# A change to a kernel

A Trainium2 kernel in raw Bass. Each change is traced through the code before it is run; then its result is given, and at the end why.

## The inputs

From the reference program:

~~~python
D_MODEL = 1024
BATCH = 1
SEQ = 512
DEPTH = 4
N_MIXERS = 3
D_FF = 4 * D_MODEL
Q_BLOCK = 128
ROPE_BASE = 10000.0
EPS = 1e-6
NEG_INF = -1e30
MLA_HEADS = 8
MLA_Q_RANK = 256
MLA_KV_RANK = 128
MLA_NOPE = 128
MLA_ROPE = 64
MLA_V = 128
SB_HEADS = 16
SB_HEAD_DIM = D_MODEL // SB_HEADS
RET_HEADS = 4
RET_KEY_DIM = D_MODEL // RET_HEADS
RET_VAL_DIM = 2 * D_MODEL // RET_HEADS
RET_CHUNK = 128
N_MLA_LAYERS = (DEPTH + 2) // 3
N_SB_LAYERS = (DEPTH + 1) // 3
N_RET_LAYERS = DEPTH // 3
DEPTH_2 = 1
HEAD_DIM = 64
ROPE_DIMS = HEAD_DIM // 4
ROPE_THETA = 500000.0
NORM_EPS = 1e-6
NEG_INF_2 = -1e30
NSA_HEADS = 8
NSA_KV_GROUPS = 2
NSA_Q_PER_KV = NSA_HEADS // NSA_KV_GROUPS
CMP_BLOCK = 32
CMP_STRIDE = 16
CMP_HIDDEN = 256
SLC_BLOCK = 64
SLC_TOPN = 16
FORCE_SCORE = 1e3
WIN = 512
NSA_QBLOCK = 64
DIL_PATTERNS = ((128, 1), (512, 4), (2048, 16))
DIL_GROUPS = len(DIL_PATTERNS)
DIL_HEADS_PER_GROUP = 4
DIL_WIDTH = DIL_HEADS_PER_GROUP * HEAD_DIM
DIL_BLOCK = 128
def setup_inputs(seed=0):
    out = dict(first_inputs(seed))
    for name, value in second_inputs(seed + 1).items():
        if name != "x":
            out[name + "_2"] = value
    return out
def setup_inputs(seed=0):
    import zlib
    import numpy as np
    out = dict(_drawn_inputs(seed))
    spreads = {}
    factors = {'mla_q_norm': 4.087,
     'ret_gn_g': 2.841,
     'norm1_g_2': 5.163,
     'nsa_q_norm_2': 8.0,
     'nsa_k_norm_2': 8.0,
     'cmp_pe_k_2': 8.0,
     'cmp_pe_v_2': 7.553,
     'dil_q_norm_2': 8.0,
     'dil_k_norm_2': 8.0,
     'norm2_g_2': 13.544}
    for name, (base, spread) in spreads.items():
        noise = np.random.default_rng([zlib.crc32(name.encode()), seed]).standard_normal(out[name].shape)
        drawn = base * np.exp(spread * noise) if base else spread * noise
        out[name] = __import__('jax').numpy.asarray(drawn.astype(out[name].dtype))
    for name, factor in factors.items():
        out[name] = (out[name] * factor).astype(out[name].dtype)
    return out
~~~

## The kernel

This version passes the check below. Parts that the changes do not touch are left out, as marked.

~~~python
from collections import Counter, namedtuple
from contextlib import ExitStack
import numpy as np
import concourse.bass as bass
from concourse import mybir
T = 512
D = 1024
P = 128
C = D // P
TB = T // P
FF = 4 * D
LAYERS = 4
# ... lines 13 to 16 left out
AHEAD = 2
LIN_BANKS = 4
MLA_H, MLA_NOPE, MLA_ROPE, MLA_V = 8, 128, 64, 128
SB_H, SB_D = 16, 64
RET_H = 4
NSA_H, NSA_G, HD = 8, 2, 64
# ... lines 23 to 28 left out
BLOCK = 16
SPARSE = 128
# ... lines 31 to 39 left out
ADA_COLS = 1536
ADA_GROUPS = 6 * D // ADA_COLS
ADA_FIRST = 2 * D
# ... lines 43 to 49 left out
UNITS = 18
STATS = 2 * UNITS
ARENA = 52
# ... lines 53 to 64 left out
MAT_WIDTHS = {"ident": P, "rot_mla": P, "rot_nsa": P, "window": P}
PHASE_WIDTHS = {
    "mla": {"causal": T},
    "sb": {"strict": P, "fill_future": P, "suffix": P, "minus_ones": P},
# ... lines 69 to 72 left out
PHASE_OFFSET = {"mla": 2 * T, "ret": 2 * T, "peer": 2 * T}
# ... lines 74 to 80 left out
def head_tiles(what):
    order = head_order()
    return sum(2 if kind == "s" else 1 for kind, _ in order[:order.index(what) + 1])
def due(step, steps, count):
    return range(step * count // steps, (step + 1) * count // steps)
# ... lines 86 to 91 stand in the diff
    f32, f16, i32, u32 = mybir.dt.float32, mybir.dt.float16, mybir.dt.int32, mybir.dt.uint32
    ACT, ALU, AX = mybir.ActivationFunctionType, mybir.AluOpType, mybir.AxisListType
    n_slots = sum(slots_of(s) for s in stages)
    ctx = ExitStack()
    with ctx:
        def sb(name, shape, dt=f32):
            return ctx.enter_context(nc.sbuf_tensor(name, shape, dt))
        def sem(name):
            return ctx.enter_context(nc.semaphore(name))
        x = sb("x", [P, C, T])
        h = sb("h", [P, C, T])
        rows = sb("rows", [P, ARENA + C + 2 + 7, T])
        arena = rows[:, 0:ARENA, :]
        y = rows[:, ARENA:ARENA + C, :]
        rinv = rows[:, ARENA + C, :]
        tmp = rows[:, ARENA + C + 1, :]
        pc = rows[:, ARENA + C + 2:ARENA + C + 9, :].rearrange("p c t -> p (c t)")
        ring = sb("ring", [P, RING, SLOT])
        halves = sb("halves", [P, RING, 2, SLOT], f16)
        lasting = sb("lasting", [P, T + P + VEC_COLS])
# ... lines 112 to 114 left out
        scalars = sb("scalars", [P, 192])
# ... lines 116 to 119 left out
        same = sb("same", [P, 8 * E2_PART], f16)
# ... lines 121 to 126 left out
        ps = ctx.enter_context(nc.psum_tensor("ps", [P, 8, T], f32))
        ident, rot_mla, rot_nsa, window = (mat[:, i, :] for i in range(4))
# ... lines 129 to 134 left out
        arena16 = arena[:, :, :].bitcast(f16).rearrange("p c (a t) -> p c a t", a=2)
# ... lines 136 to 144 left out
        def const(kind, name):
            at = PHASE_OFFSET.get(kind, 0)
            for k, w in PHASE_WIDTHS[kind].items():
                if k == name:
                    return pc[:, at:at + w]
                at += w
            raise KeyError(name)
# ... lines 152 to 156 left out
        s_phase = sem("phase_loaded")
# ... lines 158 to 190 left out
        s_ac = sem("scalar_chain")
# ... lines 192 to 207 left out
        s_pt = sem("probs_transposed")
        s_ptc = sem("probs_copied")
        s_pv = sem("mixed_values")
        s_o = sem("head_out")
        s_oh = sem("head_out_high")
# ... lines 213 to 218 stand in the diff
        s_dec = sem("decayed")
        s_gated = sem("gated")
        s_merge = sem("merged")
        s_gains = sem("head_gains")
        s_stat = sem("head_squares")
# ... lines 224 to 256 left out
        def mla_rows():
            rows = []
            for hd in range(MLA_H):
                half = slice(64 * (hd % 2), 64 * (hd % 2) + 64)
# ... lines 261 to 271 left out
        def nsa_pairs():
            pairs = []
            for j in range(4):
                for qb in range(TB):
                    q = slice(qb * P, qb * P + P)
                    n = (qb + 1) * P
                    for br in range(3):
                        pair = []
                        for g in range(NSA_G):
                            hd = 4 * g + j
                            half = slice(64 * g, 64 * g + 64)
# ... lines 283 to 292 left out
                            pair.append(Row([seg], gates[:, qb, 3 * hd + br:3 * hd + br + 1], ok, j, qb,
                                            br == 0, br == 2, arena16[:, j] if qb == TB - 1 and br == 2 else None,
                                            64 * g, 64))
                        pairs.append(pair)
            return pairs
        def dil_pairs():
            pairs = []
            for c in range(2):
                for qb in range(TB):
                    q = slice(qb * P, qb * P + P)
                    n = (qb + 1) * P
                    pair = []
                    for odd in range(2):
                        half = slice(64 * odd, 64 * odd + 64)
                        segs = []
                        for g in range(DIL_G):
                            at = 256 + 256 * g + 64 * (2 * c + odd)
                            segs.append(Seg([(arena[half, 8 + 4 * g + c, q], arena[half, 10 + 4 * g + c, 0:n])], n,
                                            const("nsa", f"dil{g}")[:, (TB - 1 - qb) * P:T],
                                            [(P, nat(kb)[:, at:at + 64]) for kb in range(qb + 1)]))
                        pair.append(Row(segs, None, None, 4 + c, qb, True, True,
                                        arena16[:, 8 + c] if qb == TB - 1 else None, 64 * odd, 64))
                    pairs.append(pair)
            return pairs
        cmp_k = arena[:, 48, 0:32]
        cmp_v = arena[:, 48, 64:192]
# ... lines 319 to 324 stand in the diff
        unit_rows = list(range(6)) + list(range(8, 20))
        unit_gains = [v("nsa_q")] * 4 + [v("nsa_k", 1), v("nsa_k", 2)]
        for g in range(DIL_G):
            unit_gains += [v("dil_q", g)] * 2 + [v("dil_k", g)] * 2
        part_rows = E2_PART * DENSE // T
        acts = rows[:, 0:2 * part_rows, :].rearrange("p c t -> p (c t)").rearrange("p (e t) -> p e t", t=DENSE)
        acts16 = acts.bitcast(f16).rearrange("p e (b a t) -> p e a b t", a=2, t=BLOCK)
# ... lines 332 to 342 left out
        digits16 = half2[:, 24 * T:25 * T].bitcast(f16).rearrange("p (a n o) -> p a n o", a=2, o=2)
        keys16 = half2[:, 25 * T:25 * T + picked].bitcast(f16).rearrange("p (g c k) -> p g c k", c=2, k=PEER_K)
        iota16_h = half2[:, 16 * T + TB * CANDS:16 * T + TB * CANDS + PEER_K // 2].bitcast(f16)
        match = half2[:, 4 * T:8 * T].bitcast(f16).rearrange("p (n a) -> p n a", a=PEER_K)
# ... lines 347 to 378 left out
        def _(sp):
# ... lines 380 to 383 left out
            def stream(lo, hi, freed=s_used):
                whole = (hi - lo) // RING if lo >= RING else 0
                if whole > 1:
                    with sp.Fori(0, whole) as i:
                        for j in range(RING):
                            sp.wait_ge(freed, i * RING + (lo + j - RING + 1))
                            sp.dma_start(ring[:, (lo + j) % RING, :], wstream[i * RING + (lo + j)])\
                                .then_inc(s_slot[(lo + j) % RING], 16)
# ... lines 392 to 394 left out
            def stream_with_ada(lo, base):
                with sp.Fori(0, ADA_GROUPS) as g:
                    for j in range(C):
                        sp.wait_ge(s_used, g * C + (lo + j - RING + 1))
                        sp.dma_start(ring[:, (lo + j) % RING, :], wstream[g * C + (lo + j)])\
                            .then_inc(s_slot[(lo + j) % RING], 16)
# ... lines 401 to 413 left out
            for n, (kind, layer) in enumerate(stages):
                end = at + slots_of((kind, layer))
# ... lines 416 to 419 left out
                elif kind in PHASE_WIDTHS:
# ... lines 421 to 425 left out
                    lo = PHASE_OFFSET.get(kind, 0)
                    wide = sum(PHASE_WIDTHS[kind].values())
                    sp.dma_start(pc[:, lo:lo + wide], phase[kind]).then_inc(s_phase, 16)
                    if kind in ("mla", "ret"):
                        sp.dma_start(pc[:, 6 * T:7 * T].bitcast(i32), positions.to_broadcast([P, T]))\
                            .then_inc(s_phase, 16)
# ... lines 432 to 451 left out
        def _(pool):
            def weights_low(j, loops=0):
                pool.wait_ge(s_whigh, loops + (j + 1))
                nc.gpsimd.tensor_tensor(halves[:, j % RING, 1, :], ring[:, j % RING, :], halves[:, j % RING, 0, :],
                                        ALU.subtract).then_inc(s_wlow, 1)
# ... lines 457 to 463 left out
            def lows(lo, hi):
                whole = (hi - lo) // RING
                if whole:
                    with pool.Fori(0, whole) as i:
                        for j in range(RING):
                            weights_low(lo + j, i * RING)
                for n in range(lo + whole * RING, hi):
                    weights_low(n)
            done, end, updates = 0, 0, 0
            for n, stage in enumerate(stages):
                if n:
                    lows(done, end + AHEAD)
                squares = y if stage[0] == "peer" else h
                for k in (0, 2):
                    pool.wait_ge(s_xsq, C * n + k + 2)
                    nc.gpsimd.tensor_tensor(squares[:, k, :], squares[:, k, :], squares[:, k + 1, :],
                                            ALU.add).then_inc(s_first_pairs, 1)
# ... lines 481 to 486 stand in the diff
                lows(done, end + AHEAD)
                done = end + AHEAD
                for k in range(POOL_ADDS):
                    pool.wait_ge(s_normed_out, C * updates + k + 1)
# ... lines 491 to 493 left out
            lows(done, first + SPLIT_AHEAD)
# ... lines 495 to 509 left out
            for stretch, count in enumerate(STEPS):
# ... lines 511 to 523 left out
        def _(pe):
# ... lines 525 to 547 left out
            def token_means(squares, place, first, last, done=s_mean):
# ... lines 549 to 551 left out
                if last:
                    mm.then_inc(done, 1)
            def token_norms(place):
                seen["minv"] += 1
                pe.wait_ge(s_minv, seen["minv"])
                for tb in range(TB):
                    mm = nc.tensor.matmul(ps[:, place, tb * P:tb * P + P], mean_inv[:, tb:tb + 1].to_broadcast([P, P]),
                                          ident, start=True, stop=True)
# ... lines 560 to 627 left out
            def row_blocks(rows, places):
# ... lines 629 to 632 left out
                for i in range(len(rows) + lag + 2):
# ... lines 634 to 643 left out
                    if lag <= i < len(rows) + lag:
# ... lines 645 to 647 left out
                        for sg in r.segs:
# ... lines 649 to 651 left out
                            src = probs(places, i - lag)
# ... lines 653 to 658 left out
                    if i >= lag + 2:
                        r = rows[i - lag - 2]
                        gi = group_of.index(r.group)
                        if r.qb == 0 and r.start and gi >= 2:
                            pe.wait_ge(s_o, base_group + gi - 1)
# ... lines 664 to 667 left out
                        todo = [(s, kb, nk, va) for s, sg in enumerate(r.segs) for kb, (nk, va) in enumerate(sg.values)]
# ... lines 669 to 671 left out
                        mm.then_inc(s_pv, 1)
# ... lines 673 to 675 left out
                pe.wait_ge(s_o, seen["group"])
# ... lines 677 to 684 left out
            def first_sums():
# ... lines 686 to 689 left out
                for j in range(2 * C):
                    nc.tensor.matmul(b[:, j:j + 1], ada_sum[:, j * P:j * P + P], ones[:, 0:1], start=(j == 0), stop=False,
                                     skip_group_check=True)
# ... lines 693 to 700 left out
            def mla(layer):
# ... lines 702 to 731 left out
                for tb in range(TB):
                    for half in range(2):
# ... lines 734 to 736 left out
                        mm.then_inc(s_used if tb == TB - 1 and half else s_tile, 1)
# ... lines 738 to 748 left out
                linear([arena16[:, k] for k in range(C)], 8, after=after)
            def ffn(layer, with_ada):
# ... lines 751 to 753 left out
                with pe.Fori(0, FF // P // 8 - 1) as i:
                    for j in range(8):
                        pe.wait_ge(s_evac, i * 8 + (t0 + j - LIN_BANKS + 1))
                        pe.wait_ge(s_wlow, i * 8 + (n0 + j + 1))
                        for k in range(C):
                            mm = split_tile(ps[:, (t0 + j) % LIN_BANKS, :], (n0 + j) % RING,
                                            slice(k * P, k * P + P), h16[:, k], k == 0, k == C - 1)
# ... lines 761 to 767 left out
                    output_norm(m)
                linear([hidden[:, k] for k in range(FF // P)], C, after=after)
            def stick_breaking():
                input_norm(h)
                linear([h16[:, k] for k in range(C)], 16, True)
# ... lines 773 to 819 stand in the diff
                input_norm(h)
                for hd in range(RET_H):
                    linear([h16[:, k] for k in range(C)], 4, hd == 0)
                    linear_tokens(1)
# ... lines 824 to 838 left out
                    for m in range(4):
                        n = seen["rv"]
                        if n >= 2:
                            pe.wait_ge(s_o, seen["group"] - 1)
# ... lines 843 to 847 left out
                        mm.then_inc(s_pv, 1)
# ... lines 849 to 853 left out
            def pair_rows(pairs, places, fill):
# ... lines 855 to 857 left out
                for i in range(n + lag + 1):
# ... lines 859 to 869 left out
                    if lag <= i < n + lag:
                        pair = pairs[i - lag]
                        at = 0
                        for s in range(len(pair[0].segs)):
                            for c, row in enumerate(pair):
# ... lines 875 to 879 left out
                                src = probs(places, 2 * (i - lag) + c)
# ... lines 881 to 887 left out
                    if i >= lag + 1:
                        pair = pairs[i - lag - 1]
                        group = pair[0].group
                        if pair[0].qb == 0 and pair[0].start and group >= 2:
                            pe.wait_ge(s_o, base_group + group - 1 - pairs[0][0].group)
                        seen["ptc"] += 2 * len(pair[0].segs)
                        pe.wait_ge(s_ptc, seen["ptc"])
                        todo = [(s, kb) for s, sg in enumerate(pair[0].segs) for kb in range(len(sg.values))]
# ... lines 896 to 903 left out
                        mm.then_inc(s_pv, 1)
# ... lines 905 to 907 left out
                pe.wait_ge(s_o, seen["group"])
            def nsa():
# ... lines 910 to 919 left out
                def turn(u, src, n):
# ... lines 921 to 929 left out
                    lo = P * (u % UNITS)
# ... lines 931 to 963 left out
                for kind in range(2):
                    for m in range(2):
                        b = bank()
                        for late in range(2):
                            w = slot()
                            src = arena16[:, 44 + 2 * kind + late].rearrange("p a (g c s) -> p a g c s", g=NSA_G, s=8)
# ... lines 970 to 1160 left out
        def _(act):
# ... lines 1162 to 1204 left out
            def mean_roots(place):
                seen["mean"] += 1
                act.wait_ge(s_mean, seen["mean"])
                nc.scalar.activation(mean_root, ps[:, place, 0:TB], ACT.Sqrt, scale=1.0 / D,
                                     bias=epsb[:, 0:1]).then_inc(s_mroot, 1)
# ... lines 1210 to 1213 left out
            def split_input(shift, squares=h, place=IN_NORM[0], first=0, begun=False):
# ... lines 1215 to 1218 left out
                for k in range(C):
                    act.wait_ge(s_scaled, seen["scaled"] + k + 1)
                    if shift is not None:
                        nc.scalar.activation(h16[:, k, 0], y[:, k, :], ACT.Identity,
                                             bias=mod[:, shift + k:shift + k + 1]).then_inc(s_hhigh, 1)
# ... lines 1224 to 1242 left out
            def row_blocks(rows, places):
# ... lines 1244 to 1246 left out
                for i in range(len(rows) + lag + 3):
                    if i < len(rows):
                        r = rows[i]
                        keys = sum(sg.keys for sg in r.segs)
                        buf = probs(places, i)[:, 0:keys]
                        act.wait_ge(s_negmax, base_row + i + 1)
                        nc.scalar.activation(buf, buf, ACT.Exp, scale=q_neg[:, r.qb:r.qb + 1],
                                             bias=row_bias[:, i % 4:i % 4 + 1],
                                             accum_out=small[:, 4 + i % 4:5 + i % 4]).then_inc(s_prob, 1)
                    if lag <= i < len(rows) + lag:
                        r = rows[i - lag]
                        if i - lag >= len(places.turned):
                            act.wait_ge(s_pv, base_pv + i - lag - len(places.turned) + 1)
                        for s, sg in enumerate(r.segs):
# ... lines 1261 to 1264 left out
                            nc.scalar.activation(turned(places, i - lag)[s][0:nk, 0:n], ps[0:nk, 3 + g % 3, 0:n],
                                                 ACT.Copy).then_inc(s_ptc, 1)
                            seen["pt"] += 1
                    if i >= lag + 3 and rows[i - lag - 3].dest is not None:
                        r = rows[i - lag - 3]
                        act.wait_ge(s_pv, base_pv + i - lag - 2)
                        nc.scalar.activation(r.dest[:, 0], ps[r.out_lo:r.out_lo + r.out_n, 6 + gi % 2, :],
                                             ACT.Copy).then_inc(s_oh, 1)
# ... lines 1273 to 1276 left out
            def mla():
# ... lines 1278 to 1289 left out
                nc.scalar.activation(arena[:, 28, :], b, ACT.Copy, scale=1.0 / W_SCALE).then_inc(s_evac, 1)
                for root, place, features in ((kv_root, KV_NORM[0], 128), (q_root, Q_MEANS, 256)):
                    seen["latmean"] += 1
                    act.wait_ge(s_latmean, seen["latmean"])
                    nc.scalar.activation(root, ps[:, place, 0:TB], ACT.Sqrt, scale=1.0 / features,
                                         bias=eps_weighted[:, 0:1]).then_inc(s_latroot, 1)
# ... lines 1296 to 1312 left out
            def ffn(with_ada):
                split_input(3 * C)
                t0, u0, r0, d0 = seen["tile"], seen["used"], seen["relu"], seen["hid"]
                with act.Fori(0, FF // P // 8) as i:
                    for j in range(8):
# ... lines 1318 to 1329 left out
                        nc.scalar.activation(hidden[:, bass.ds(i * 8 + j, 1), 0, :]
                                             .rearrange("p o t -> p (o t)"), relu, ACT.Copy).then_inc(s_hid, 1)
# ... lines 1332 to 1337 left out
                for n in range(FF // P):
                    feed(u0 + n + 1 + AHEAD)
                    if with_ada and n < ADA_PIECES:
# ... lines 1341 to 1343 left out
                        nc.scalar.activation(ada_high[:, n * D:n * D + D], ada_sum[:, n * D:n * D + D], ACT.Copy)\
# ... lines 1345 to 1352 left out
            def stick_breaking():
                split_input(0)
                for m in range(16):
                    weighted(arena[:, m, :], 1, scale=SB_D ** -0.5 if m < 8 else 1.0)
# ... lines 1357 to 1388 stand in the diff
                    use(4)
                t = seen["tile"]
                seen["tile"] += 1
                nc.scalar.activation(dst, ps[:, t % LIN_BANKS, :], ACT.Copy, scale=1.0 / W_SCALE).then_inc(s_evac, 1)
            def retention():
# ... lines 1394 to 1396 left out
                for hd in range(RET_H):
# ... lines 1398 to 1405 left out
                    for m in range(4):
                        seen["pv"] += 1
                        act.wait_ge(s_pv, seen["pv"])
                        b = ps[:, 6 + m % 2, :]
                        square(y[:, 4 + m, :], b)
                        nc.scalar.activation(y[:, m, :], b, ACT.Copy).then_inc(s_o, 1)
# ... lines 1412 to 1414 left out
            def pair_rows(pairs, places, between):
                lag, n = places.lag, len(pairs)
                base_row, base_pv, base_pt = seen["row"], seen["pv"], seen["pt"]
                for i in range(n + lag + 2):
                    between(i)
                    if i < n:
                        for c, row in enumerate(pairs[i]):
                            at = 2 * i + c
                            buf = probs(places, at)[:, 0:sum(sg.keys for sg in row.segs)]
# ... lines 1424 to 1427 left out
                    if lag <= i < n + lag:
                        pair = pairs[i - lag]
                        if 2 * (i - lag) >= len(places.turned):
                            act.wait_ge(s_pv, base_pv + i - lag - len(places.turned) // 2 + 1)
# ... lines 1432 to 1440 left out
                    if i >= lag + 2 and pairs[i - lag - 2][0].dest is not None:
                        row = pairs[i - lag - 2][0]
                        act.wait_ge(s_pv, base_pv + i - lag - 1)
                        nc.scalar.activation(row.dest[:, 0], ps[:, 5 + row.group % 2, :], ACT.Copy).then_inc(s_oh, 1)
                seen["row"] += 2 * n
                seen["pv"] += n
            def nsa():
# ... lines 1448 to 1450 left out
                for m in range(20):
# ... lines 1452 to 1457 left out
                    else:
                        for g in range(NSA_G):
                            for odd in range(2):
                                last = nc.scalar.activation(arena[64 * odd:64 * odd + 64, m, 256 * g:256 * g + 256],
                                                            b[64 * g:64 * g + 64, odd:T:2], ACT.Copy,
                                                            scale=1.0 / W_SCALE)
                        last.then_inc(s_evac, 1)
                def roots(n):
                    seen["stat"] += 1
                    act.wait_ge(s_stat, seen["stat"])
                    nc.scalar.activation(y[0:STATS, 4, 0:n], ps[0:STATS, 6, 0:n], ACT.Sqrt, scale=1.0 / HD,
                                         bias=epsb[0:STATS, 0:1]).then_inc(s_statr, 1)
# ... lines 1470 to 1636 left out
        def _(dve):
            seen = Counter()
            def link(ins):
                seen["vd"] += 1
                ins.then_inc(s_vd, 1)
                dve.wait_ge(s_vd, seen["vd"])
# ... lines 1643 to 1645 left out
            def mul(out_, a, b):
                return nc.vector.tensor_tensor(out_, a, b, ALU.mult)
# ... lines 1648 to 1704 left out
            def head_low(r, gi):
                dve.wait_ge(s_oh, seen["group"] + 1)
                nc.vector.tensor_tensor(r.dest[:, 1], ps[r.out_lo:r.out_lo + r.out_n, 6 + gi % 2, :], r.dest[:, 0],
                                        ALU.subtract).then_inc(s_o, 1)
                seen["group"] += 1
# ... lines 1710 to 1775 left out
            def angles(inv, parts=(0, 1)):
# ... lines 1777 to 1780 left out
                for i in parts:
# ... lines 1782 to 1787 left out
                    for part in TWO_PI:
                        link(nc.vector.scalar_tensor_tensor(out=r, in0=k, scalar=-part, in1=src, op0=ALU.mult,
                                                            op1=ALU.add))
                        src = r
# ... lines 1792 to 1798 left out
            def row_blocks(rows, places, between):
# ... lines 1800 to 1803 left out
                for i in range(len(rows) + lag + 4):
                    if i < len(rows):
# ... lines 1806 to 1810 left out
                        buf = probs(places, i)
# ... lines 1812 to 1828 left out
                    if 1 <= i < len(rows) + 1:
                        r = rows[i - 1]
                        keys = sum(sg.keys for sg in r.segs)
                        buf = probs(places, i - 1)[:, 0:keys]
# ... lines 1833 to 1842 left out
            def mla():
                first = seen["mla"] == 0
                for k, name in enumerate(("q_norm", "q_norm", "kv_norm")):
                    own = latent_gains[k]
                    at = v(name, 2 * seen["mla"] + k) if k < 2 else v(name, seen["mla"])
                    last = nc.vector.tensor_scalar(own, at, 1.0 / W_SCALE, None, ALU.mult)
                    if k == 2:
                        last.then_inc(s_latgain, 1)
                split_input(0, 0, begun=first)
                angles(v("inv_mla"), (0,))
                for k in range(3):
# ... lines 1854 to 1856 left out
                    nc.vector.scalar_tensor_tensor(out=latent16[:, k, 1], in0=ps[:, (seen["tile"] + k) % LIN_BANKS, :],
                                                   scalar=latent_gains[k], in1=latent16[:, k, 0], op0=ALU.mult,
                                                   op1=ALU.subtract).then_inc(s_evac, 1)
# ... lines 1860 to 1892 left out
            def ffn(with_ada):
                split_input(2, 3 * C)
                d0, base = seen["hid"], seen["ada"]
                with dve.Fori(0, FF // P // 8) as i:
                    for j in range(8):
# ... lines 1898 to 1901 left out
                        nc.vector.tensor_tensor(chunk[:, 1, :], (rinv, tmp)[j % 2][:, :], chunk[:, 0, :],
                                                ALU.subtract).then_inc(s_hidl, 1)
# ... lines 1904 to 1909 left out
                if with_ada:
                    for n in range(ADA_PIECES):
# ... lines 1912 to 1914 left out
                        nc.vector.tensor_tensor(ada_low[:, piece], ada_sum[:, piece], ada_high[:, piece],
                                                ALU.subtract).then_inc(s_adal, 1)
# ... lines 1917 to 1931 left out
            def ada_groups(m):
                for g in (2 * m - 2, 2 * m - 1):
                    seen["adag"] += 1
                    dve.wait_ge(s_adag, seen["adag"])
                    own = tmp.rearrange("p (a n) -> p a n", n=P)
                    diagonal = ident.rearrange("p (a n) -> p a n", a=1).to_broadcast([P, TB, P])
                    mul(own, ps[:, 6 + g % 2, :].rearrange("p (a n) -> p a n", n=P), diagonal).then_inc(s_adax, 1)
                    dve.wait_ge(s_adax, seen["adag"])
                    link(nc.vector.tensor_reduce(out=mod[:, TB * g:TB * g + TB], in_=own, axis=AX.X, op=ALU.add))
# ... lines 1941 to 1970 stand in the diff
                split_input(0, 0)
                angles(v("inv_ret"))
                seen["trig"] += 2
                dve.wait_ge(s_trig, seen["trig"])
                cos, sin = pc[:, 0:T], pc[:, T:2 * T]
                for hd in range(RET_H):
                    tiles(4)
                    for a in (16, 18):
                        first, second = arena[:, a, :], arena[:, a + 1, :]
                        mul(y[:, 4, :], first, cos).then_inc(s_vd, 1)
                        mul(y[:, 5, :], second, sin).then_inc(s_vd, 1)
                        mul(y[:, 6, :], second, cos).then_inc(s_vd, 1)
                        seen["vd"] += 3
                        link(mul(y[:, 7, :], first, sin))
                        nc.vector.tensor_tensor(first, y[:, 4, :], y[:, 5, :], ALU.subtract).then_inc(s_rot, 1)
# ... lines 1986 to 1988 left out
                    decay = const("ret", "decay")[:, hd * T:hd * T + T]
                    for kb in range(TB):
# ... lines 1991 to 1993 left out
                        mul(arena[:, 28 + kb, 0:w], ps[:, 4 + kb % 2, 0:w], decay[:, 0:w]).then_inc(s_dec, 1)
# ... lines 1995 to 2002 left out
            def pair_rows(pairs, places):
# ... lines 2004 to 2006 left out
                for i in range(n + lag + 3):
# ... lines 2008 to 2030 left out
                    if i >= lag + 3 and pairs[i - lag - 3][0].dest is not None:
                        row = pairs[i - lag - 3][0]
                        dve.wait_ge(s_oh, seen["group"] + 1)
                        nc.vector.tensor_tensor(row.dest[:, 1], ps[:, 5 + row.group % 2, :], row.dest[:, 0],
                                                ALU.subtract).then_inc(s_o, 1)
                        seen["group"] += 1
                    if 1 <= i < n + 1:
                        for c, row in enumerate(pairs[i - 1]):
                            rw = 2 * (i - 1) + c
                            buf = probs(places, rw)[:, 0:sum(sg.keys for sg in row.segs)]
# ... lines 2041 to 2049 left out
            def nsa():
# ... lines 2051 to 2061 left out
                dve.wait_ge(s_phase, seen["phase"])
# ... lines 2063 to 2076 left out
                def roped(u, chunk, cos_, sin_, n):
# ... lines 2078 to 2082 left out
                    mul(chunk, chunk, ps[:, 6 + u % 2, 0:n]).then_inc(s_rope, 1)
# ... lines 2084 to 2094 left out
                unit, ended, used = 0, marks["up_tl"], base + 54
# ... lines 2096 to 2368 left out
CLAMP = 40.0
LOWEST = -3.0e38
W_SCALE = 256.0
# ... lines 2372 to 2407 left out
        for hd in range(RET_H):
# ... lines 2409 to 2426 left out
        both = np.concatenate([up, a["w_up_dil_2"]], 0)
# ... lines 2428 to 2489 left out
    weights = np.concatenate([w for s in stages for w in stage_slots(s, a)], 0)
# ... lines 2491 to 2519 left out
~~~

## The check

Each version is built for the chip and then run in the instruction-level simulator with its race detector on. The run must end, and the outputs must be finite and agree with the reference within bounds. A version can fail by a data race, a semaphore race, a deadlock, NaN or inf, wrong values, a read of memory that it has not written, or a refusal by the build. The simulator fills memory that was never written with NaN and refuses most reads of bytes that still belong to an earlier tile.

## Change 1, to the kernel above

~~~diff
--- before.py
+++ after.py
@@ -86,6 +86,8 @@
 def slots_of(stage):
     return {"mla": 4 + 1 + 1 + 3 + 8, "sb": 32, "ret": 64, "ffn": 64,
             "nsa": 20 + 4 + 8 + 1 + 4 + 1 + 16 + 6 + 8, "peer": 8 + 256}[stage[0]]
+STICK = (((0, 3, 0), (0, 1, P)), ((1, 3, 0), (1, 1, P)), ((0, 2, 0), (1, 2, 2 * P)), ((0, 0, 0),), ((1, 0, 0),))
+PAIR = len(STICK)
 Seg = namedtuple("Seg", "products keys mask values")
 Row = namedtuple("Row", "segs gate ok group qb start stop dest out_lo out_n")
 def build(nc, wstream, u_rows, v_rows, ada, ada_first, vecs, mats, phase, x_in, positions, out, stages):
@@ -213,6 +215,10 @@
         s_z = sem("logits")
         s_zc = sem("logits_clamped")
         s_sp = sem("softplus")
+        s_sbc = sem("stick_constants")
+        s_zhead = sem("first_head_logits")
+        s_logh = sem("log_high")
+        s_logl = sem("log_low")
         s_log = sem("log_one_minus")
         s_suf = sem("suffix_added")
         s_stick = sem("stick")
@@ -319,6 +325,14 @@
         cmp_h = arena[:, 48, 192:192 + 8 * 32].rearrange("p (a c) -> p a c", a=8)
         def nat(kb):
             return arena[:, 20 + 2 * kb:22 + 2 * kb, :].rearrange("p a t -> p (a t)")
+        stick_e = [y[:, i, :] for i in range(4)]
+        stick_soft = [y[:, 4 + i, :] for i in range(4)]
+        stick_log16 = arena16[:, 28:28 + 2 * PAIR]
+        stick_a = arena[:, 28 + 2 * PAIR:28 + 4 * PAIR, :]
+        whole16 = tmp.bitcast(f16)
+        suffix16, minus16 = whole16[:, 0:P], whole16[:, P:2 * P]
+        fill16, ident16 = [tmp.bitcast(mybir.dt.bfloat16)[:, at * P:at * P + P] for at in (2, 3)]
+        stick_at = {(c, kb): (u, slice(at, at + T - kb * P)) for u, unit in enumerate(STICK) for c, kb, at in unit}
         def next_layer(at):
             return any(s[1] == at + 1 and s[1] < LAYERS for s in stages)
         spreads = arena[0:STATS, 28:33, :].rearrange("p c t -> p (c t)")
@@ -481,6 +495,14 @@
                 if n == 0:
                     lows(0, AHEAD)
                 done = end + AHEAD
+                if stage[0] == "sb":
+                    lows(done, end + 24 + AHEAD)
+                    done = end + 24 + AHEAD
+                    for n in range(SB_H // 2 * PAIR):
+                        pool.wait_ge(s_logh, n + 1)
+                        pair = stick_log16[:, PAIR * (n // PAIR % 2) + n % PAIR]
+                        nc.gpsimd.tensor_tensor(pair[:, 1], stick_soft[n % 4], pair[:, 0], ALU.subtract)\
+                            .then_inc(s_logl, 1)
                 end += slots_of(stage)
                 if stage[0] in ("nsa", "peer"):
                     continue
@@ -773,47 +795,78 @@
                 linear_tokens(2)
                 pe.wait_ge(s_evac, seen["tile"])
                 wait(s_phase, "phase")
-                jobs = [(hd, kb) for hd in range(SB_H) for kb in (3, 2, 1, 0)]
-                def logits(n):
-                    hd, kb = jobs[n]
-                    half = slice(64 * (hd % 2), 64 * (hd % 2) + 64)
-                    if n >= 6:
-                        pe.wait_ge(s_stick, n - 5)
-                    nc.tensor.matmul(ps[:, n % 6, 0:T - kb * P], arena[half, 8 + hd // 2, kb * P:kb * P + P],
-                                     arena[half, hd // 2, kb * P:T], start=True, stop=True,
-                                     skip_group_check=True).then_inc(s_z, 1)
-                def suffix(n):
-                    hd, kb = jobs[n]
-                    w = T - kb * P
-                    pe.wait_ge(s_log, n + 1)
-                    b = ps[:, n % 6, :]
-                    nc.tensor.matmul(b[:, 0:w], const("sb", "suffix"), h[:, 4 * (hd % 2) + kb, 0:w], start=False, stop=False,
-                                     skip_group_check=True)
-                    for later in range(kb + 1, TB):
-                        nc.tensor.matmul(b[:, (later - kb) * P:w], const("sb", "minus_ones"),
-                                         h[:, 4 * (hd % 2) + later, 0:T - later * P],
-                                         start=False, stop=False, skip_group_check=True)
-                    nc.tensor.matmul(b[:, 0:P], ident, const("sb", "fill_future"), start=False, stop=True,
-                                     skip_group_check=True).then_inc(s_suf, 1)
-                def mixed(hd):
-                    pe.wait_ge(s_stick, 4 * hd + 4)
-                    if hd >= 2:
-                        pe.wait_ge(s_o, hd - 1 + seen["group"])
-                    lo = 64 * (hd % 2)
+                pe.wait_ge(s_sbc, 4)
+                def logits(p, units, head=0):
+                    for u in units:
+                        n = PAIR * p + u
+                        if n >= 6:
+                            pe.wait_ge(s_stick, n - 5)
+                    def score(u, c, kb, at):
+                        half = slice(64 * c, 64 * c + 64)
+                        nc.tensor.matmul(ps[:, (PAIR * p + u) % 6, at:at + T - kb * P],
+                                         arena[half, 8 + p, kb * P:kb * P + P], arena[half, p, kb * P:T],
+                                         start=(at == 0), stop=False, skip_group_check=True)
+                    def fill(u, at):
+                        return nc.tensor.matmul(ps[:, (PAIR * p + u) % 6, at:at + P], ident16, fill16, start=False,
+                                                stop=False, skip_group_check=True)
+                    if len(units) == 1:
+                        c, kb, at = STICK[units[0]][head]
+                        if head:
+                            pe.wait_ge(s_zhead, p + 1)
+                        score(units[0], c, kb, at)
+                        fill(units[0], at).then_inc(s_z if head else s_zhead, 1)
+                    else:
+                        for s in range(len(STICK[units[0]])):
+                            for u in units:
+                                score(u, *STICK[u][s])
+                        for u in units:
+                            for c, kb, at in STICK[u]:
+                                mm = fill(u, at)
+                            mm.then_inc(s_z, 1)
+                def logs(p, c, kb):
+                    unit, cols = stick_at[c, kb]
+                    return [stick_log16[:, PAIR * (p % 2) + unit, i, cols] for i in range(2)]
+                def suffix(p, u):
+                    pe.wait_ge(s_logl, PAIR * p + max(u, 2) + 1)
+                    b = ps[:, (PAIR * p + u) % 6, :]
+                    todo = [(suffix16, at, part) for c, kb, at in STICK[u] for part in logs(p, c, kb)]
+                    todo += [(minus16, at + (later - kb) * P, part) for c, kb, at in STICK[u]
+                             for later in range(kb + 1, TB) for part in logs(p, c, later)]
+                    for k, (matrix, at, part) in enumerate(todo):
+                        mm = nc.tensor.matmul(b[:, at:at + part.shape[-1]], matrix, part, start=False,
+                                              stop=(k == len(todo) - 1), skip_group_check=True)
+                    mm.then_inc(s_suf, 1)
+                def mixed(p):
+                    pe.wait_ge(s_stick, PAIR * p + PAIR)
+                    if p >= 2:
+                        pe.wait_ge(s_o, p - 1 + seen["group"])
                     for kb in range(TB):
-                        mm = nc.tensor.matmul(ps[lo:lo + 64, 6 + hd % 2, kb * P:T],
-                                              nat(kb)[:, hd * 64:hd * 64 + 64],
-                                              y[:, 4 * (hd % 2) + kb, 0:T - kb * P],
-                                              start=(kb == 0), stop=(kb == TB - 1), skip_group_check=True)
+                        for c in range(2):
+                            unit, cols = stick_at[c, kb]
+                            mm = nc.tensor.matmul(ps[64 * c:64 * c + 64, 6 + p % 2, kb * P:T],
+                                                  nat(kb)[:, (2 * p + c) * 64:(2 * p + c) * 64 + 64],
+                                                  stick_a[:, PAIR * (p % 2) + unit, cols],
+                                                  start=(kb == 0), stop=(kb == TB - 1), skip_group_check=True)
                     mm.then_inc(s_pv, 1)
-                for n in range(len(jobs) + 4):
-                    if n < len(jobs):
-                        logits(n)
-                    if 2 <= n < len(jobs) + 2:
-                        suffix(n - 2)
-                    if n >= 7 and (n - 7) % 4 == 0 and (n - 7) // 4 < SB_H:
-                        mixed((n - 7) // 4)
-                seen["group"] += SB_H
+                for p in range(SB_H // 2 + 1):
+                    last = p == SB_H // 2
+                    if not last:
+                        logits(p, (0, 1))
+                    if p:
+                        suffix(p - 1, 3)
+                    if not last:
+                        logits(p, (2,))
+                    if p:
+                        suffix(p - 1, 4)
+                    if not last:
+                        logits(p, (2,), 1)
+                        logits(p, (3, 4))
+                    if p:
+                        mixed(p - 1)
+                    if not last:
+                        for u in range(3):
+                            suffix(p, u)
+                seen["group"] += SB_H // 2
                 pe.wait_ge(s_o, seen["group"])
                 linear([arena16[:, k] for k in range(C)], 8, after=output_norm)
             def retention():
@@ -1357,32 +1410,39 @@
                 for half in range(2):
                     for tb in range(TB):
                         tokens_copy(arena[:, 20 + 2 * tb + half, :], tb)
-                jobs = [(hd, kb) for hd in range(SB_H) for kb in (3, 2, 1, 0)]
                 nc.scalar.preload_act_table_set("natural_log_exp_and_others")
-                for n in range(len(jobs) + 5):
-                    if n < len(jobs):
-                        hd, kb = jobs[n]
-                        e = arena[:, 28 + kb, 0:T - kb * P]
-                        act.wait_ge(s_zc, n + 1)
-                        nc.scalar.activation(e, e, ACT.Exp).then_inc(s_ac, 1)
-                        seen["ac"] += 1
-                        act.wait_ge(s_ac, seen["ac"])
-                        nc.scalar.activation(e, e, ACT.Ln, bias=1.0).then_inc(s_sp, 1)
-                    if 2 <= n < len(jobs) + 2:
-                        hd, kb = jobs[n - 2]
-                        if hd >= 2 and kb == 3:
-                            act.wait_ge(s_pv, seen["pv"] + hd - 1)
-                        act.wait_ge(s_suf, n - 1)
-                        w = T - kb * P
-                        nc.scalar.activation(y[:, 4 * (hd % 2) + kb, 0:w], ps[:, (n - 2) % 6, 0:w], ACT.Exp)\
-                            .then_inc(s_stick, 1)
-                    if n >= 8 and n % 4 == 0:
-                        hd = n // 4 - 2
-                        lo = 64 * (hd % 2)
-                        act.wait_ge(s_pv, seen["pv"] + hd + 1)
-                        nc.scalar.activation(arena16[lo:lo + 64, hd // 2, 0], ps[lo:lo + 64, 6 + hd % 2, :],
-                                             ACT.Copy).then_inc(s_oh, 1)
-                seen["pv"] += SB_H
+                def softplus(p, u):
+                    n = PAIR * p + u
+                    buf = stick_e[n % 4]
+                    act.wait_ge(s_zc, n + 1)
+                    nc.scalar.activation(buf, buf, ACT.Exp).then_inc(s_ac, 1)
+                    seen["ac"] += 1
+                    act.wait_ge(s_ac, seen["ac"])
+                    nc.scalar.activation(buf, buf, ACT.Ln, bias=1.0).then_inc(s_sp, 1)
+                def weights(p, u):
+                    if u == 0 and p >= 2:
+                        act.wait_ge(s_pv, seen["pv"] + p - 1)
+                    act.wait_ge(s_suf, PAIR * p + u + 1)
+                    nc.scalar.activation(stick_a[:, PAIR * (p % 2) + u, :], ps[:, (PAIR * p + u) % 6, :], ACT.Exp)\
+                        .then_inc(s_stick, 1)
+                for p in range(SB_H // 2 + 1):
+                    last = p == SB_H // 2
+                    if not last:
+                        softplus(p, 0)
+                        softplus(p, 1)
+                    if p:
+                        weights(p - 1, 3)
+                        weights(p - 1, 4)
+                    if not last:
+                        for u in range(2, PAIR):
+                            softplus(p, u)
+                    if p:
+                        act.wait_ge(s_pv, seen["pv"] + p)
+                        nc.scalar.activation(arena16[:, p - 1, 0], ps[:, 6 + (p - 1) % 2, :], ACT.Copy).then_inc(s_oh, 1)
+                    if not last:
+                        for u in range(3):
+                            weights(p, u)
+                seen["pv"] += SB_H // 2
                 output()
             def tokens_copy(dst, tb):
                 if tb == 0:
@@ -1941,30 +2001,41 @@
             def stick_breaking():
                 base = seen["used"]
                 split_input(0, 0)
+                dve.wait_ge(s_phase, seen["phase"])
+                for dst, src in ((suffix16, const("sb", "suffix")), (minus16, const("sb", "minus_ones")),
+                                 (fill16, const("sb", "fill_future")), (ident16, ident)):
+                    nc.vector.tensor_copy(dst, src).then_inc(s_sbc, 1)
                 tiles(16 + 8)
-                dve.wait_ge(s_phase, seen["phase"])
-                jobs = [(hd, kb) for hd in range(SB_H) for kb in (3, 2, 1, 0)]
-                for n in range(len(jobs) + 6):
-                    if n < len(jobs):
-                        hd, kb = jobs[n]
-                        w = T - kb * P
-                        dve.wait_ge(s_z, n + 1)
-                        nc.vector.tensor_scalar(arena[:, 28 + kb, 0:w], ps[:, n % 6, 0:w], CLAMP, None, ALU.min)\
-                            .then_inc(s_zc, 1)
-                    if n >= 9 and n % 4 == 1:
-                        hd = n // 4 - 2
-                        lo = 64 * (hd % 2)
-                        head_low(Row(None, None, None, None, None, None, None, arena16[lo:lo + 64, hd // 2], lo, 64),
-                                 hd)
-                    if 1 <= n < len(jobs) + 1:
-                        hd, kb = jobs[n - 1]
-                        w = T - kb * P
-                        if hd >= 2 and kb == 3:
-                            dve.wait_ge(s_suf, 4 * (hd - 1))
-                        dve.wait_ge(s_sp, n)
-                        dst, e, z = h[:, 4 * (hd % 2) + kb, :], arena[:, 28 + kb, :], ps[:, (n - 1) % 6, :]
-                        link(nc.vector.tensor_tensor(dst[:, 0:w], e[:, 0:w], z[:, 0:w], ALU.max))
-                        mul(dst[:, 0:P], dst[:, 0:P], const("sb", "strict")).then_inc(s_log, 1)
+                def clamped(p, u):
+                    n = PAIR * p + u
+                    dve.wait_ge(s_z, n + 1)
+                    nc.vector.tensor_scalar(stick_e[n % 4], ps[:, n % 6, :], CLAMP, None, ALU.min).then_inc(s_zc, 1)
+                def softplus(p, u):
+                    n = PAIR * p + u
+                    dve.wait_ge(s_sp, n + 1)
+                    if u == 0 and p >= 2:
+                        dve.wait_ge(s_suf, PAIR * (p - 1))
+                    if n >= 4:
+                        dve.wait_ge(s_logl, n - 3)
+                    dst = stick_soft[n % 4]
+                    link(nc.vector.tensor_tensor(dst, stick_e[n % 4], ps[:, n % 6, :], ALU.max))
+                    nc.vector.tensor_copy(stick_log16[:, PAIR * (p % 2) + u, 0], dst).then_inc(s_logh, 1)
+                for p in range(SB_H // 2 + 1):
+                    last = p == SB_H // 2
+                    if not last:
+                        for u in (0, 1):
+                            clamped(p, u)
+                        for u in (0, 1):
+                            softplus(p, u)
+                        for u in range(2, PAIR):
+                            clamped(p, u)
+                        for u in range(2, PAIR):
+                            softplus(p, u)
+                    if p:
+                        dve.wait_ge(s_oh, seen["group"] + 1)
+                        nc.vector.tensor_tensor(arena16[:, p - 1, 1], ps[:, 6 + (p - 1) % 2, :], arena16[:, p - 1, 0],
+                                                ALU.subtract).then_inc(s_o, 1)
+                        seen["group"] += 1
                 output(1)
             def retention():
                 base = seen["used"]
~~~

### Trace

1. Hunks in order.
- `STICK`: 5 units per head pair, `PAIR = 5`, each unit 512 columns (128+384, 128+384, 256+256, 512, 512).
- New semaphores `s_sbc`, `s_zhead`, `s_logh`, `s_logl`.
- Views: `stick_e` = y rows 0-3, `stick_soft` = y rows 4-7, `stick_log16` = arena rows 28-37, `stick_a` = rows 38-47, four 16-bit constants in `tmp`.
- Pool: `lows` up to `end + 24 + AHEAD`, then 40 subtracts `soft - high`, `s_logh` to `s_logl`.
- PE: `logits`, `suffix` on banks n % 6, `mixed` on bank 6 + p % 2.
- ACT: `softplus`, `weights`, whole-bank copy on `s_oh`.
- DVE: constant copies, `clamped`, `softplus`, low subtract on `s_o`; the `strict` multiply is removed.

2. Counts. Eight pairs give 40 increments each of `s_z`, `s_zc`, `s_sp`, `s_logh`, `s_logl`, `s_suf`, `s_stick`, in ascending n on every engine. `logits(p,(2,))` with head 0 raises `s_zhead`, head 1 raises `s_z`, so unit 2 counts once. `s_pv`, `s_oh`, `s_o` rise 8 times, matching `+= SB_H // 2`. The waits on the seven semaphores with 40 increments are absolute, which fits the one sb layer, (4+1)//3 = 1. Rows end at 47, under `ARENA = 52`.

3. Is there a cycle? Trip p=1 on PE:
- `logits(1,(0,1))`: n=5 no wait, n=6 waits `s_stick >= 1`, from `weights(0,0)` at the end of ACT trip 0, after `suffix(0,0)` at the end of PE trip 0.
- `suffix(0,3)` waits `s_logl >= 4`, from DVE trip 0.
- `logits(1,(2,))`: n=7, `s_stick >= 2`.
- `suffix(0,4)`: `s_logl >= 5`.
- `logits(1,(3,4))`: n=8, 9 need `s_stick >= 3, 4`. The value 4 is `weights(0,3)`, behind ACT `softplus(1,0..1)` (`s_zc >= 7`, needs `s_z >= 7`, already issued) and `s_suf >= 4`, already issued.
- `mixed(0)`: `s_stick >= 5`, `weights(0,4)`, needs `s_suf >= 5`, issued.
- `suffix(1,0..2)`: `s_logl >= 8`, DVE `softplus(1,2)` after `clamped(1,4)` (`s_z >= 10`, issued).
DVE's `s_oh` wait closes trip 1, after its softplus work; ACT's copy needs `s_pv` from `mixed(0)`, issued before those suffixes. On p=8 only suffix 3, 4, `mixed(7)` and the copies remain. No cycle forms.

4. Pool order. The 26 lows must finish before the subtracts. The last 8 slots belong to the output `linear`; two of them are split ahead. Whether ACT's `feed` reaches slot `end+25` before its loop is decided by lines left out. `AHEAD` is the lead the printed `feed(u0 + n + 1 + AHEAD)` uses, and 16 + 8 = 24 uses match. The inner `for n` shadows the stage index; the `enumerate` rebinds it, and the printed remainder uses `updates` and `k`. GpSimd operands are all SBUF, each lane on its own partition.

5. Reuse of `stick_e[n % 4]`. `clamped` n=4 writes y row 0; its last reader is the max of n=0, closed by `link`. Trip 0 runs clamps 2, 3, 4 (rows 2, 3, 0), all free. Trip 1: clamps 5, 6 (rows 1, 2) follow linked maxes 1, 2; clamps 7, 8, 9 (rows 3, 0, 1) follow maxes 3, 4, 5. ACT's Ln precedes each max through `s_sp`.

6. Reuse of `stick_soft`. Max n waits `s_logl >= n-3`: the pool subtract of n-4 is done, and it waited `s_logh >= n-3`, so the DVE copy of n-4 is done too.

7. Reuse of `stick_log16`. `softplus(p,0)` waits `s_suf >= 5(p-1)`: for p=2, 5, all suffixes of pair 0. Pool's low write follows `s_logh`, hence that wait. Reads: units 0-2 need logs of units 0-2 (`max(u,2)+1`); unit 3 reads unit 3, 0, 2; unit 4 reads 4, 1, 2. Each is under its wait.

8. Reuse of `stick_a`. `weights(p,0)` waits `s_pv >= p-1`, `mixed(p-2)` finished. `mixed(p)` waits `s_stick >= 5p+5`.

9. Banks 0-5. Logits n waits `s_stick >= n-5`, the Exp read of n-6. Clamp follows `s_z`, max follows `s_sp`, the suffix follows `s_logl`, the Exp follows `s_suf`. One engine at a time holds the bank.

10. Row tiles in one bank? Units 0, 1, 3, 4 keep one head per bank, so the concurrent K=64 tiles use different banks. Unit 2 holds both heads: the Trainium skill's page "PSUM — Partial Sum Buffer" says different row tiles may not write one bank together. `pe.wait_ge(s_zhead, p + 1)` puts head 1's score after head 0's fill completes, and matmuls complete in order. The fill spans all 128 rows, so it shares rows with the score before it rather than being a disjoint row tile. In `mixed` the two outputs are column tiles in separate quadrants, which that page allows.

11. Written-bits. The score at `at == 0` has `start=True` and clears the bank's bits on all quadrants (M=128). The second score lands on clear bits and overwrites; fills and suffixes add. In unit 2 `suffix(p-1,4)` sits between the halves but in bank (5p-1) % 6, not (5p+2) % 6. In `mixed`, each `kb == 0` start clears only its own two quadrants.

12. Values without `strict`. The fill now enters before the clamp. Masked entries get a very negative logit: Exp gives 0, Ln(1+0) = 0, max(0, z) = 0, so the log term is zero as before. `fill16` is bf16, whose range holds -1e30, and a finite near -3e38 (bf16 max 3.39e38). The fill's value is left out. Softplus in f16 high plus low needs z under 65504; sb weights carry no factor. Suffix offsets `at + (later-kb)*P` with width `T - later*P` end at 512, or at 256 for head 0 of unit 2: unit 0, kb=1, later=3 gives 128+256, width 128.

13. `tmp` constants. `tmp` is 2048 bytes; the four views take 256 each, bytes 0-1023, disjoint. PE waits `s_sbc >= 4`, the full count. The copies follow `split_input(0, 0)` on DVE with no link, only `s_phase`. Does DVE's `split_input` still read `tmp`, or PE's `input_norm`? Those bodies are left out. The printed `seen["phase"]` wait is moved, not changed.

14. Head outputs. `arena16[:, p-1, 0]` overwrites q row p-1 after `s_pv >= p`; the q readers precede `mixed(p-1)` on PE. Both heads' logits for pair p-1 are finished by then. The DVE low follows `s_oh`; `mixed(p+2)` waits `s_o >= p+1`. y's earlier readers (`h16` split) end before the linears that precede `s_z`.

15. Weighing. No printed line gives a certain fault. The riskiest new access is the two-head bank of unit 2, closed by `pe.wait_ge(s_zhead, p + 1)`. Remaining exposure is the unlinked write of `tmp` and the pool's 26 lows, both resting on omitted lines. The version is expected to pass.

Verdict before the run: it passes the check (chance of passing: 70 in 100).

### Result

The version passed the check. It also gave the right result on a Trainium2 chip.

## Why change 1 passed

A near version failed with a data race:

~~~text
PsumBankConflict: PSUM bank conflict (core 0): PE WRITE(ps) and the earlier PE WRITE(ps) both use PSUM bank 2, partitions 0-31, and nothing orders them: the earlier instruction is PE instruction #2994 and engine PE is only synchronized with PE instructions through #2985. PSUM collision: two Tensor Engine matmuls from different row tiles (stationary operands at SBUF partitions 0 and 64, tiling mode 64x128) write the same PSUM bank quadrant (partitions 0-127 and 0-127) without ordering. The PE array runs different row tiles of one tiling mode concurrently; on trn2 this is NRT error 1004 (PSUM_COLLISION) at 4 or more fp32 columns per matmul and silently wrong sums at 1-2 columns.
[cut]
~~~

From that version to this one:

~~~diff
--- before.py
+++ after.py
@@ -217,4 +217,5 @@
         s_sp = sem("softplus")
         s_sbc = sem("stick_constants")
+        s_zhead = sem("first_head_logits")
         s_logh = sem("log_high")
         s_logl = sem("log_low")
@@ -796,23 +797,31 @@
                 wait(s_phase, "phase")
                 pe.wait_ge(s_sbc, 4)
-                def logits(p, units):
+                def logits(p, units, head=0):
                     for u in units:
                         n = PAIR * p + u
                         if n >= 6:
                             pe.wait_ge(s_stick, n - 5)
-                    for s in range(max(len(STICK[u]) for u in units)):
+                    def score(u, c, kb, at):
+                        half = slice(64 * c, 64 * c + 64)
+                        nc.tensor.matmul(ps[:, (PAIR * p + u) % 6, at:at + T - kb * P],
+                                         arena[half, 8 + p, kb * P:kb * P + P], arena[half, p, kb * P:T],
+                                         start=(at == 0), stop=False, skip_group_check=True)
+                    def fill(u, at):
+                        return nc.tensor.matmul(ps[:, (PAIR * p + u) % 6, at:at + P], ident16, fill16, start=False,
+                                                stop=False, skip_group_check=True)
+                    if len(units) == 1:
+                        c, kb, at = STICK[units[0]][head]
+                        if head:
+                            pe.wait_ge(s_zhead, p + 1)
+                        score(units[0], c, kb, at)
+                        fill(units[0], at).then_inc(s_z if head else s_zhead, 1)
+                    else:
+                        for s in range(len(STICK[units[0]])):
+                            for u in units:
+                                score(u, *STICK[u][s])
                         for u in units:
-                            for c, kb, at in STICK[u] if len(units) == 1 else STICK[u][s:s + 1]:
-                                half = slice(64 * c, 64 * c + 64)
-                                nc.tensor.matmul(ps[:, (PAIR * p + u) % 6, at:at + T - kb * P],
-                                                 arena[half, 8 + p, kb * P:kb * P + P], arena[half, p, kb * P:T],
-                                                 start=(at == 0), stop=False, skip_group_check=True)
-                        if len(units) == 1:
-                            break
-                    for u in units:
-                        for c, kb, at in STICK[u]:
-                            mm = nc.tensor.matmul(ps[:, (PAIR * p + u) % 6, at:at + P], ident16, fill16, start=False,
-                                                  stop=False, skip_group_check=True)
-                        mm.then_inc(s_z, 1)
+                            for c, kb, at in STICK[u]:
+                                mm = fill(u, at)
+                            mm.then_inc(s_z, 1)
                 def logs(p, c, kb):
                     unit, cols = stick_at[c, kb]
@@ -846,7 +855,10 @@
                     if p:
                         suffix(p - 1, 3)
+                    if not last:
+                        logits(p, (2,))
+                    if p:
                         suffix(p - 1, 4)
                     if not last:
-                        logits(p, (2,))
+                        logits(p, (2,), 1)
                         logits(p, (3, 4))
                     if p:
~~~

The riskiest place is unit 2 of `STICK`, `((0, 2, 0), (1, 2, 2 * P))`. It puts both heads of a pair into one bank, `(PAIR * p + u) % 6`, which is bank 2 for p = 0. The two score matmuls take 64-partition operands, `slice(64 * c, 64 * c + 64)`, so they start at partitions 0 and 64: different row tiles. The Trainium skill's page "PSUM — Partial Sum Buffer" states the rule: different row tiles may not use one bank at the same time, and software must order them. The message agrees.

The near version issued both scores of unit 2 back to back, through `STICK[u] if len(units) == 1`, with no wait between them. The message names bank 2 and stationary operands at partitions 0 and 64, so these two scores are likely the pair, at p = 0.

The passing version splits the unit. Head 0's fill raises `s_zhead`, and `pe.wait_ge(s_zhead, p + 1)` holds head 1's score until that fill completes. Matmuls complete in program order, so head 0's score has completed too. Placing `suffix(p - 1, 4)` between the halves changes only what TensorE does meanwhile; that order without the wait was not run. Units 0, 1, 3 and 4 hold one head per bank and need no such wait.

The trace in hindsight. Step 10 decided it: it singled out unit 2 as the only bank with two row tiles and closed it on `pe.wait_ge(s_zhead, p + 1)`, the wait the near version lacked. Step 3 leaves out ACT's `weights(7, 3)` and `weights(7, 4)`, which also remain on p=8.

Steps 4, 12 and 13 rested on left-out lines: ACT's `feed`, the value of `fill_future`, and whether `split_input` or `input_norm` uses `tmp`. The run ended, so the pool's lows up to `end + 24 + AHEAD` (24 in the added call, after the stage's first `AHEAD`) do not deadlock. The race detector raised nothing on the unlinked `tmp` copies. The outputs stayed finite and within bounds without the `strict` multiply, on these inputs. The chip run gave the right result as well, which is separate evidence from the simulator's pass.

To carry over. When a change packs two 64-partition heads into one PSUM bank, check each bank quadrant for matmuls of one tiling mode whose stationary operands start at different row tiles, and look for a completion semaphore wait or an explicit drain between them; issue order on TensorE alone does not separate row tiles of one tiling mode.
